# A change to a kernel

A Trainium2 kernel in Tile. Each change is traced through the code before it is run; then its result is given, and at the end why.

## The inputs

From the reference program:

~~~python
D_MODEL = 1024
BATCH = 1
SEQ = 256
DEPTH = 1
N_HEADS = 8
HEAD_DIM = 64
ATTN_WIDTH = N_HEADS * HEAD_DIM
MOBA_BLOCK = 256
MOBA_TOPK = 3
Q_CHUNK = 64
ROPE_THETA = 500000.0
ROT_DIM = HEAD_DIM // 4
CONV_GROUPS = 8
CONV_WIDTH = 512
CONV_K = 3
D_FF = 2816
FFN_CONV_K = 3
GATE_WIDTH = 2 * D_MODEL
IN_WIDTH = 3 * ATTN_WIDTH + 3 * CONV_WIDTH + GATE_WIDTH
DEEPNORM_ALPHA = (2.0 * DEPTH) ** 0.25
DEEPNORM_BETA = (8.0 * DEPTH) ** -0.25
LN_EPS = 1e-5
kernel_name = "hybrid_moba_shortconv_convffn_deepnorm"
_drawn_inputs = setup_inputs
def setup_inputs(seed: int = 0) -> dict:
    key = jax.random.key(seed)
    ks = jax.random.split(key, 16)
    f32 = jnp.float32
    nrm = lambda k, shape, s: jax.random.normal(k, shape, f32) * s
    return {
        "x": jax.random.normal(ks[0], (BATCH, SEQ, D_MODEL), f32),
        "positions": jnp.broadcast_to(jnp.arange(SEQ, dtype=jnp.int32), (BATCH, SEQ)),
        "w_in": nrm(ks[1], (DEPTH, D_MODEL, IN_WIDTH), D_MODEL ** -0.5),
        "b_gate": nrm(ks[2], (DEPTH, GATE_WIDTH), 0.1),
        "w_attn_out": nrm(ks[3], (DEPTH, ATTN_WIDTH, D_MODEL), ATTN_WIDTH ** -0.5),
        "conv_w_mix": nrm(ks[4], (DEPTH, CONV_K, CONV_WIDTH), CONV_K ** -0.5),
        "w_conv_out": nrm(ks[5], (DEPTH, CONV_WIDTH, D_MODEL), CONV_WIDTH ** -0.5),
        "w_o": nrm(ks[6], (DEPTH, D_MODEL, D_MODEL), DEEPNORM_BETA * D_MODEL ** -0.5),
        "ln1_g": 1.0 + nrm(ks[7], (DEPTH, D_MODEL), 0.02),
        "ln1_b": nrm(ks[8], (DEPTH, D_MODEL), 0.02),
        "w_up": nrm(ks[9], (DEPTH, D_MODEL, 2 * D_FF), D_MODEL ** -0.5),
        "conv_w_ffn": nrm(ks[10], (DEPTH, FFN_CONV_K, 2 * D_FF), FFN_CONV_K ** -0.5),
        "w_down": nrm(ks[11], (DEPTH, D_FF, D_MODEL), DEEPNORM_BETA * D_FF ** -0.5),
        "ln2_g": 1.0 + nrm(ks[12], (DEPTH, D_MODEL), 0.02),
        "ln2_b": nrm(ks[13], (DEPTH, D_MODEL), 0.02),
    }
def setup_inputs(seed=0):
    import zlib
    import numpy as np
    out = dict(_drawn_inputs(seed))
    spreads = {}
    factors = {'b_gate': 5.188, 'ln1_g': 2.749, 'ln1_b': 2.867, 'ln2_g': 2.891, 'ln2_b': 2.747}
    for name, (base, spread) in spreads.items():
        noise = np.random.default_rng([zlib.crc32(name.encode()), seed]).standard_normal(out[name].shape)
        drawn = base * np.exp(spread * noise) if base else spread * noise
        out[name] = __import__('jax').numpy.asarray(drawn.astype(out[name].dtype))
    for name, factor in factors.items():
        out[name] = (out[name] * factor).astype(out[name].dtype)
    return out
~~~

## The kernel

This version passes the check below. Parts that the changes do not touch are left out, as marked.

~~~python
import math
from contextlib import ExitStack
import concourse.bass as bass
import concourse.tile as tile
from concourse import mybir
from concourse._compat import with_exitstack
F32 = mybir.dt.float32
F32R = mybir.dt.float32r
BF16 = mybir.dt.bfloat16
I32 = mybir.dt.int32
AF = mybir.ActivationFunctionType
ALU = mybir.AluOpType
P = 128
S = 256
D = 1024
KT = D // P
H = 8
HD = 64
AW = 512
CW = 512
# ... lines 21 to 29 left out
TWO_PI = 6.283185307179586
PI_LO = 3.1415925
MAGIC = 12582912.0
def two_pi_parts(n, bits):
    parts, rest = [], TWO_PI
    for _ in range(n):
        e = math.floor(math.log2(rest))
        q = 2.0 ** (e - bits + 1)
        c = math.floor(rest / q) * q
        parts.append(c)
        rest -= c
# ... lines 41 to 49 stand in the diff
    for c in range(1, GROUPS):
        order.append(("u", c))
        if c in DOWN_AFTER:
            order.append(("d", DOWN_AFTER.index(c)))
    done = sum(kind == "d" for kind, _ in order)
    return order + [("d", d) for d in range(done, GROUPS)]
DOWN_AFTER = (3, 5, 7, 9)
FFN_ORDER = ffn_order()
def plan():
    chunks, units, first = [], [], {}
    def chunk(*us):
        c, off = len(chunks), 0
        chunks.append([])
        for k, n, blocks in us:
            chunks[c].append(len(units))
            units.append((c, off, k, n, blocks))
            off += k * n
        assert off <= CHUNK
    def mark(name):
        first[name] = len(units)
    def cols(w, c0):
# ... lines 71 to 85 stand in the diff
        mark(("g", pr))
        cols("w_in", OFF_G + pr * 256)
    for half in range(2):
        for nm in ("ao", "co"):
            mark((nm, half))
            chunk(*[(4, 256, [(nm, 0, 4, half * 512 + u * 256, half * 512 + u * 256 + 256)]) for u in range(2)])
    mark("wo")
    for k in range(0, 8, 2):
        rows("w_o", k)
    for kind, c in [("u", 0)] + FFN_ORDER:
        mark((kind, c))
        if kind == "d":
            rows("w_dn", 2 * c)
            continue
# ... lines 100 to 104 left out
def transfers(chunks, units):
    out, at = [], 0
# ... lines 107 to 116 left out
def layer_kernel(ctx: ExitStack, tc: tile.TileContext, x, wpack, cpack, ln1_g, ln1_b, ln2_g, ln2_b, out):
    nc = tc.nc
    cst = ctx.enter_context(tc.tile_pool(name="cst", bufs=1))
    big = ctx.enter_context(tc.tile_pool(name="big", bufs=1))
    wp = ctx.enter_context(tc.tile_pool(name="wp", bufs=1))
    tmp = ctx.enter_context(tc.tile_pool(name="tmp", bufs=1))
    psum = ctx.enter_context(tc.tile_pool(name="psum", bufs=4, space=bass.MemoryType.PSUM))
    single = ExitStack()
    ps_pool = single.enter_context(tc.tile_pool(name="ps", bufs=4, space=bass.MemoryType.PSUM))
    ctx.enter_context(tc.manual_schedule())
    def acc_bank(name):
        return psum.tile([P, 512], F32, tag="acc", name=name)
# ... lines 129 to 143 stand in the diff
            t = wp.tile([P, CHUNK], F32, tag="raw", name=f"raw{i}", bufs=RAW_BUFS)
# ... lines 145 to 152 stand in the diff
    def split_start(u):
        issue_dma(units[u]["chunk"] + RAW_BUFS - 1)
        alloc(u, "h", "wh")
        alloc(u, "l", "wl")
    def split_h(u):
        issue_dma(units[u]["chunk"] + RAW_BUFS - 1)
        alloc(u, "h", "wh")
        nc.scalar.activation(units[u]["h"], raw_of(u), AF.Copy)
    def split_l(u):
        alloc(u, "l", "wl")
        nc.vector.tensor_tensor(units[u]["l"], raw_of(u), units[u]["h"].bitcast(F32), op=ALU.subtract)
    def raw_of(u):
        un = units[u]
        k, n = un["shape"]
        return raws[un["chunk"]][:, un["off"]:un["off"] + k * n].rearrange("p (k n) -> p k n", k=k)
    def split_part(u, k0, k1, eng=None):
        un = units[u]
        hl_split(un["h"][:, k0:k1], un["l"][:, k0:k1], raw_of(u)[:, k0:k1], eng)
    def split(u, eng=None):
        if u < len(units) and units[u]["h"] is None:
            split_start(u)
            split_part(u, 0, units[u]["shape"][0], eng)
    def hl_split(h, l, src, eng=None):
        nc.scalar.activation(h, src, AF.Copy)
        (eng or nc.vector).tensor_tensor(l, src, h.bitcast(F32), op=ALU.subtract)
# ... lines 178 to 196 left out
    PCOL = [slice(0, 128), slice(128, 384)]
    neghalf = cst.tile([P, 1], F32, name="neghalf")
    nc.gpsimd.memset(neghalf, -0.5)
    neghalf2 = cst.tile([P, 1], F32, name="neghalf2")
    invf = cst.tile([P, 8], F32, name="invf")
    for i, f in enumerate(INV_FREQ):
        nc.gpsimd.memset(invf[:, i:i + 1], f)
    consts = cst.tile([P, 162], F32, name="consts")
    nc.sync.dma_start(consts, cpack)
    posi = consts[:, 160:162].bitcast(I32)
    xT = big.tile([P, KT, 2, S], F32R, tag="xT", name="xT")
    xh, xl = xT[:, :, 0], xT[:, :, 1]
    def w_ffn(tap, j):
        return consts[:, tap * 44 + j:tap * 44 + j + 1]
    def bias_gate(j):
        return consts[:, 132 + j:133 + j]
# ... lines 213 to 237 stand in the diff
        nc.tensor.matmul(o, al, bh, start=False, stop=stop)
    def unit_rows(u, k0, banks, ah, al, first, last, ts=(0, 1)):
        un = units[u]
        nk = un["shape"][0]
        for t in ts:
            for k in range(nk):
                mm3(banks[t], ah[:, k0 + k, t * P:(t + 1) * P], al[:, k0 + k, t * P:(t + 1) * P],
                    un["h"][:, k, :], un["l"][:, k, :], first and k == 0, last and k == nk - 1)
    def unit_cols(u, o, bh, bl, n0=0):
        un = units[u]
        nk = un["shape"][0]
        for k in range(nk):
            wh, wl = un["h"][:, k, n0:n0 + P], un["l"][:, k, n0:n0 + P]
            nc.tensor.matmul(o, wh, bh[:, k, :], start=k == 0, stop=False)
            nc.tensor.matmul(o, wh, bl[:, k, :], start=False, stop=False)
            nc.tensor.matmul(o, wl, bh[:, k, :], start=False, stop=k == nk - 1)
    def unit_cols_wide(u, bank, b):
        un = units[u]
        nk = un["h"].shape[1]
        for k in range(nk):
            nc.tensor.matmul(bank, un["h"][:, k, :], b[:, k].rearrange("p a s -> p (a s)"), start=k == 0, stop=False)
        for k in range(nk):
            nc.tensor.matmul(bank[:, 0:S], un["l"][:, k, :], b[:, k, 0], start=False, stop=k == nk - 1)
    LA = 4
    cur = {"u": 0}
    def ahead(u):
        for v in range(cur["u"], u + LA + 1):
            split(v)
        cur["u"] = max(cur["u"], u + LA + 1)
# ... lines 267 to 275 stand in the diff
        nc.vector.transpose(out.rearrange("p q g i -> p g q i"), rows.rearrange("p (g q j) -> p g q j", g=4, j=32))
    qk = big.tile([P, 2, 2, AW], F32, tag="rows", name="qk")
    qks = big.tile([P, 2, QUADS, 2, 4, 32], F32, tag="x", name="qks")
    qkT = big.tile([P, 2, KT, S], F32R, tag="b16", name="qkT")
    vpt = big.tile([P, 3584], F32R, tag="c16", name="vpt")
    vp = vpt[:, 0:2048].rearrange("p (t g e d) -> p t g e d", t=2, g=4, e=4)
    PT = vpt[:, 2048:3584].rearrange("p (a j n) -> p a j n", a=2, j=2)
    aT = big.tile([P, 2, 4, S], F32R, tag="d8", name="aT")
    yT = big.tile([P, 2, 4, S], F32R, tag="e8", name="yT")
    TN = {}
    def rope(t):
        xv = qk[:, t].rearrange("p a (h d) -> p (a h) d", d=HD)[:, :, 0:16].rearrange("p h (i f) -> p h i f", i=2)
        a = scratch([P, 16, 2, 8], f"ra{t}")
        b = scratch([P, 16, 2, 8], f"rb{t}")
        co = cs[:, 0, t][:, None, None, :].to_broadcast([P, 16, 2, 8])
        si = cs[:, 1, t][:, None, None, :].to_broadcast([P, 16, 2, 8])
        nc.vector.tensor_tensor(a, xv, co, op=ALU.mult)
        nc.vector.tensor_tensor(b, xv, si, op=ALU.mult)
        nc.vector.tensor_tensor(xv[:, :, 0, :], a[:, :, 0, :], b[:, :, 1, :], op=ALU.subtract)
        nc.vector.tensor_tensor(xv[:, :, 1, :], a[:, :, 1, :], b[:, :, 0, :], op=ALU.add)
    def qk_turn(t):
# ... lines 297 to 312 stand in the diff
        return qkT[:, a, 2 * n:2 * n + 2, :].rearrange("p f (b i) -> p f b i", i=32)
    def qk_high(n):
        nc.scalar.activation(qk_part(0, n), qkl(n), AF.Copy)
    def qk_low(n):
        nc.vector.tensor_tensor(qk_part(1, n), qkl(n), qk_part(0, n).bitcast(F32), op=ALU.subtract)
    SB, SM, PR = {}, {}, {}
    def scores(ps):
        for p in ps:
            SB[p] = [ps_bank(f"s{p}_{j}") for j in range(2)]
        for p in ps:
            for t in range(2):
                n = (t + 1) * P
                for a, b in ((0, 0), (0, 1), (1, 0)):
                    for j in range(2):
                        hs = slice(j * HD, (j + 1) * HD)
                        nc.tensor.matmul(SB[p][j][:, t * 256:t * 256 + n], qkT[hs, a, p, t * P:(t + 1) * P],
                                         qkT[hs, b, 4 + p, 0:n], start=a + b == 0, stop=a == 1)
    def masked(p):
        st = tmp.tile([P, 16], F32, tag="st", name=f"st{p}", bufs=4)
        sm = scratch([P, 2, 384], f"sm{p}", tag="pr", bufs=PR_BUFS)
        for t in range(2):
            for j in range(2):
                nc.vector.tensor_tensor_reduce(
                    out=sm[:, j, PCOL[t]], in0=SB[p][j][:, t * 256:t * 256 + P * (t + 1)], in1=MASK[t], scale=SCALE,
                    scalar=-3.0e38, op0=ALU.add, op1=ALU.max, accum_out=st[:, 2 * t + j:2 * t + j + 1])
        nc.vector.tensor_scalar(st[:, 4:8], st[:, 0:4], -1.0, None, op0=ALU.mult)
        SM[p] = (sm, st)
    def exps(p):
        sm, st = SM[p]
        for t in range(2):
            for j in range(2):
                i = 2 * t + j
                nc.scalar.activation(sm[:, j, PCOL[t]], sm[:, j, PCOL[t]], AF.Exp, bias=st[:, 4 + i:5 + i],
                                     accum_out=st[:, 8 + i:9 + i])
        PR[p] = (sm, st)
    def normalize(p):
        pr, st = PR[p]
        nc.vector.reciprocal(st[:, 12:16], st[:, 8:12])
# ... lines 351 to 360 stand in the diff
    def probs_write(p):
        d = turned.tile([P, QUADS, 192], F32, tag="pt", name=f"pd{p}")
# ... lines 363 to 369 stand in the diff
                              d.rearrange("(b j) q r -> j b q r", b=QUADS)[:, :, q])
        TN["pl", p] = land.rearrange("p b m i -> p m b i")
    def probs_part(a):
        return PT[:, a].rearrange("p j (m b i) -> p (j m) b i", m=3, i=32)
    def probs_high(p):
        nc.scalar.activation(probs_part(0), TN["pl", p], AF.Copy)
    def probs_low(p):
        nc.vector.tensor_tensor(probs_part(1), TN.pop(("pl", p)), probs_part(0).bitcast(F32), op=ALU.subtract)
    def attend(p):
        PR[p, "o"] = [ps_bank(f"av{p}_{j}") for j in range(2)]
        for j in range(2):
            b = PR[p, "o"][j]
            v = [vp[:, t, p, 2 * j:2 * j + 2].rearrange("p e d -> p (e d)") for t in range(2)]
            nc.tensor.matmul(b.rearrange("p (a q) -> p a q", a=2), v[0], PT[:, :, j, 0:256], start=True, stop=False)
            nc.tensor.matmul(b.rearrange("p (a q) -> p a q", a=2)[:, :, 128:256], v[1], PT[:, :, j, 256:384],
                             start=False, stop=True)
    def attend_act(p):
        PR[p, "c"] = scratch([P, 2, S], f"ac{p}")
        for j in range(2):
            hs, ls = slice(j * HD, (j + 1) * HD), slice((1 - j) * HD, (2 - j) * HD)
            nc.scalar.activation(PR[p, "c"][hs, 0], PR[p, "o"][j][hs, S:2 * S], AF.Copy)
            nc.scalar.activation(PR[p, "c"][hs, 1], PR[p, "o"][j][ls, 0:S], AF.Copy)
    def attend_dve(p):
        c = PR[p, "c"]
# ... lines 394 to 447 stand in the diff
                                 start=k == 0 and p == 0, stop=k == KT - 1 and p == 2)
    split_start(1)
    issue_dma(RAW_BUFS - 1)
    nc.vector.tensor_copy(xh[:, 0, :], raws[0][:, 0:S])
# ... lines 452 to 479 stand in the diff
        CB["h"] = [scratch([P, CW], f"ch{t}") for t in range(2)]
        for t in range(2):
            nc.scalar.activation(CB["h"][t], GB["h"][t], AF.Copy)
    def conv_z(t):
        if t == 0:
            CB["s"] = big.tile([P, 2, 2, QUADS, 4, 32], F32, tag="x", name="convs")
        z = CB["h"][t]
        nc.vector.tensor_tensor(z, GB["c"][t], z, op=ALU.mult)
        turn512(CB["s"][:, 0, t], z)
    def conv_b(t):
        turn512(CB["s"][:, 1, t], GB["b"][t])
    def conv_write(n):
        d = turned.tile([2, P, 512], F32, tag="cv", name=f"cvd{n}")
        CB["d", n] = d
        nc.sync.dma_start(d.rearrange("t p n -> p t n"), CB["s"][:, n].rearrange("p t q g i -> p t (q g i)"))
    def conv_read(n):
        if n == 0:
            CB["l"] = big.tile([P, 2, 2 * QUADS, 4, 32], F32, tag="rows", name="convl")
        dv = CB.pop(("d", n)).rearrange("t (b j) (q r) -> j (t b) q r", b=QUADS, q=QUADS)
        for q in range(QUADS):
            nc.sync.dma_start(CB["l"][32 * q:32 * q + 32, n].rearrange("j b g i -> j b (g i)"), dv[:, :, q])
# ... lines 501 to 511 stand in the diff
    def mix_low(h):
        part = [yT[:, a, 2 * h:2 * h + 2].rearrange("p g (b i) -> p g b i", i=32) for a in range(2)]
        nc.vector.tensor_tensor(part[1], CB["l"][:, 0].rearrange("p b g i -> p g b i")[:, 2 * h:2 * h + 2],
                                part[0].bitcast(F32), op=ALU.subtract)
    GB = {}
    gates = None
    def gate(j):
        nc.scalar.activation(gates[:, j % 8, j // 8, :], GB.pop(("s", j)), AF.Sigmoid, bias=bias_gate(j))
    def gate_act(j):
        GB["s", j] = scratch([P, S], f"gs{j}")
# ... lines 522 to 597 stand in the diff
        GB[j] = acc_bank(f"g{j}")
# ... lines 599 to 612 stand in the diff
        nc.gpsimd.dma_start(ln1[:, i, :], bass.AP(tensor=g.tensor, offset=g.offset, ap=[[0, P], [1, D]]))
    mT = big.tile([P, 2, KT, S], F32R, tag="c16", name="mT")
    M = {}
    def mix(i, bank):
        t = scratch([P, 2, S], f"m{i}")
        nc.vector.tensor_tensor(t, gates[:, i], bank.rearrange("p (a t) -> p a t", a=2), op=ALU.mult)
        nc.vector.tensor_tensor(t[:, 0], t[:, 0], t[:, 1], op=ALU.add)
        M[i] = t[:, 0]
    def mix_hl(i):
        hl_split(mT[:, 0, i, :], mT[:, 1, i, :], M.pop(i))
    for half in range(2):
        for e in range(2):
            ua, uc = U[("ao", half)] + e, U[("co", half)] + e
# ... lines 626 to 645 left out
    def norm_first(r, mv, ln, cs):
        nc.vector.scalar_tensor_tensor(r[:, cs], r[:, cs], mv[:, 0:1], ln[:, 0, cs], op0=ALU.subtract, op1=ALU.mult)
    x1 = big.tile([P, 2, D], F32, tag="rows", name="x1")
    x1T = big.tile([P, KT, 2, S], F32R, tag="xT", name="x1T")
    def residual(t, nh, bank, res, r, stats, piece, c0, c1):
        nc.vector.scalar_tensor_tensor(r[:, c0:c1], res[:, t, c0:c1], ALPHA, bank[:, c0 - nh * 512:c1 - nh * 512],
                                       op0=ALU.mult, op1=ALU.add)
        nc.vector.bn_stats(stats[:, piece, :], r[:, c0:c1])
    def norm1(t, r, stats):
        mv = norm_stats(r, stats, 2)
        for c in range(2):
            cc = slice(c * 512, (c + 1) * 512)
            norm_apply(x1[:, t, cc], r[:, cc], mv, ln1[:, 0, cc], ln1[:, 1, cc])
    def wo_rows(k, t, banks, nhs=(0, 1)):
        un = units[U["wo"] + k]
# ... lines 661 to 666 stand in the diff
    for k in range(8):
        for v in range(cur["u"], min(U["wo"] + k + LA + 1, U["u", 0] + 1)):
            split(v)
            cur["u"] = v + 1
        wo_rows(k, 0, banks)
        if k < 2:
            mix_hl(6 + k)
    for nh in range(2):
        residual(0, nh, banks[nh], xr, r1[0], st1[0], nh, nh * 512, nh * 512 + 512)
    norm1(0, r1[0], st1[0])
    nc.scalar.activation(neghalf2, neghalf, AF.Silu)
    banks = [acc_bank(f"o1{nh}") for nh in range(2)]
# ... lines 679 to 684 left out
    def x1_transpose(t, cs=(0, 1)):
# ... lines 686 to 700 left out
    stg = big.tile([P, 2, 2, QUADS, 4, 32], F32, tag="d8", name="stg")
    uts = big.tile([P, 2, 2 * QUADS, 4, 32], F32, tag="x", name="uts")
    UT, FF, DR, reads = {}, {}, {}, {}
    def exchange(c):
        d = turned.tile([2, P, 512], F32, tag="u", name=f"ud{c}")
        UT[c] = uts[:, c % 2]
        DR[c] = d
        TURN.dma_start(d.rearrange("t p n -> p t n"), stg[:, c % 2].rearrange("p t q g i -> p t (q g i)"))
    def collect(c):
        dv = DR.pop(c).rearrange("t (b j) (q r) -> j (t b) q r", b=QUADS, q=QUADS)
        for q in range(QUADS):
            TURN.dma_start(UT[c][32 * q:32 * q + 32].rearrange("j b g i -> j b (g i)"), dv[:, :, q])
    def unit_of(i, a):
        return UT[i // 2][:, :, 2 * a + i % 2, :]
    def conv_act(i, a):
        j = a * NP + i
# ... lines 717 to 723 stand in the diff
                                       op0=ALU.mult, op1=ALU.add)
        nc.vector.scalar_tensor_tensor(rows_of(FF["c", i][:, a]), unit_of(i, a), w_ffn(2, j), rows_of(sec[:, 0:S]),
                                       op0=ALU.mult, op1=ALU.add)
    def glu_act(i):
        FF["s", i] = scratch([P, S], f"fs{i}")
        nc.scalar.activation(FF["s", i], FF["c", i][:, 0], AF.Silu)
    def glu_dve(i):
        FF["f", i] = scratch([P, S], f"ff{i}")
        nc.gpsimd.tensor_tensor(FF["f", i], FF.pop(("s", i)), FF.pop(("c", i))[:, 1], op=ALU.mult)
    def high_act(i):
        nc.scalar.activation(f_tile(i)[:, 0, :], FF["f", i], AF.Copy)
# ... lines 735 to 740 stand in the diff
            for a in range(2):
                pending.append((at, i, 1.0, lambda i=i, a=a: conv_act(i, a), lambda i=i, a=a: conv_dve(i, a)))
            pending.append((at, i, 0.45, lambda i=i: glu_act(i), lambda i=i: glu_dve(i)))
            pending.append((at, i, 0.45, lambda i=i: high_act(i), lambda i=i: low_dve(i)))
    residual(1, 0, banks[0], xr, r1[1], st1[1], 0, 0, 512)
    x1_transpose(0)
    for k in range(4, 8):
        wo_rows(k, 1, banks, (1,))
    residual(1, 1, banks[1], xr, r1[1], st1[1], 1, 512, 1024)
    norm1(1, r1[1], st1[1])
    cur["u"] = U["u", 0] + 4
    u0 = U["u", 0]
# ... lines 753 to 775 left out
    def down(i, ts=(0, 1), nhs=(0, 1)):
        un = units[U["d", i // 2] + i % 2]
# ... lines 778 to 783 left out
    def down_part(i, bank, c):
        un = units[U["d", i // 2] + i % 2]
# ... lines 786 to 795 left out
    def slot(k, budget=1.5):
        if k in reads:
            collect(reads.pop(k))
        items = take(k, budget)
        for item in items:
# ... lines 801 to 808 left out
        for item in items:
# ... lines 810 to 863 left out
def packed(inputs):
# ... lines 865 to 868 left out
    chunks, units, _ = plan()
    rows = np.zeros((len(chunks), P, CHUNK), np.float32)
    for c, off, k, n, blocks in units:
# ... lines 872 to 895 left out
~~~

## The check

Each version is built for the chip and then run in the instruction-level simulator with its race detector on. The run must end, and the outputs must be finite and agree with the reference within bounds. A version can fail by a data race, a semaphore race, a deadlock, NaN or inf, wrong values, a read of memory that it has not written, or a refusal by the build. The simulator fills memory that was never written with NaN and refuses most reads of bytes that still belong to an earlier tile. Tile gives a tile its slot at its first write; tiles of one tag take their slots in the order in which the code first writes them, while other ready work may be reordered; a deadlock over slots is found when the kernel is built. The race detector takes semaphore waits and drains, with what follows from them, as order. Queue order serves between TensorE's matmuls and transposes, except in the row-tile case below; on another engine it does not order a compute instruction's write after an earlier compute instruction's read, whatever the distance. It also counts as data races, when nothing orders them, two engines on one PSUM bank and 32-partition quadrant, reads included; two matmuls from different row tiles of one tiling mode into one bank and quadrant; and two Pool instructions in which different Q7 cores both read or both write the same 16 partitions, the cores being counted from each operand's start partition. A wait on an engine's compute instruction covers its earlier compute instructions. Most reads of SBUF or PSUM bytes last written under another tensor's name are refused, padding included.

## Change 1, to the kernel above

~~~diff
--- before.py
+++ after.py
@@ -41,9 +41,10 @@
     parts.append(rest)
     return parts
 CHUNK = 2048
-PIECES = {0: (0, 256, 768, 1280, 1792), 1: (0, 768, 1792)}
-OFF_B, OFF_C, OFF_H, OFF_G = 3 * AW, 3 * AW + CW, 3 * AW + 2 * CW, 3 * AW + 3 * CW
+PIECES = {0: (0, 256, 768, 1280), 1: (0, 768, 1280)}
+OFF_V, OFF_B, OFF_C, OFF_H, OFF_G = 2 * AW, 3 * AW, 3 * AW + CW, 3 * AW + 2 * CW, 3 * AW + 3 * CW
 TAIL = 8
+DEBUG = True
 GROUPS = NP // 2
 def ffn_order():
     order = []
@@ -71,15 +72,13 @@
         chunk(*[(8, P, [(w, 0, 8, c0 + u * P, c0 + (u + 1) * P)]) for u in range(2)])
     def rows(w, k):
         chunk(*[(1, D, [(w, k + u, k + u + 1, 0, D)]) for u in range(2)])
-    mark("qkv")
+    mark("qk")
     for k in range(KT):
-        chunk((1, S, [("xT", k, k + 1, 0, S)]),
-              (2, 512, [("w_in", k, k + 1, 0, 1024)]),
-              (1, 512, [("w_in", k, k + 1, 1024, 1536)]))
+        chunk((1, S, [("xT", k, k + 1, 0, S)]), (2, 512, [("w_in", k, k + 1, 0, 1024)]))
     def wide(w, c0):
         for half in range(2):
             chunk(*[(2, 512, [(w, k, k + 2, c0, c0 + 512)]) for k in (4 * half, 4 * half + 2)])
-    for off in (OFF_H, OFF_C, OFF_B):
+    for off in (OFF_V, OFF_H, OFF_C, OFF_B):
         mark(off)
         wide("w_in", off)
     for pr in range(8):
@@ -129,15 +128,13 @@
     def ps_bank(name):
         return ps_pool.tile([P, 512], F32, tag="ps", name=name)
     def scratch(shape, name, bufs=None, tag="scr"):
-        return tmp.tile(shape, F32, tag=tag, name=name, bufs=bufs or 7)
-    xr = big.tile([P, 2, D], F32, tag="x", name="xr")
-    RAW_BUFS, HL_BUFS, PR_BUFS = 3, 9, 5
+        return tmp.tile(shape, F32, tag=tag, name=name, bufs=bufs or 6)
+    RAW_BUFS, HL_BUFS, PR_BUFS = 3, 9, 4
     TURN = nc.sync
     chunks, plan_units, U = plan()
     blocks = transfers(chunks, plan_units)
     units = [dict(chunk=c, off=off, shape=(k, n), h=None, l=None) for c, off, k, n, _ in plan_units]
     raws = []
-    XR_CHUNK = 20
     def issue_dma(c):
         while len(raws) <= c and len(raws) < len(chunks):
             i = len(raws)
@@ -145,8 +142,6 @@
             raws.append(t)
             for a, b, off in blocks[i]:
                 nc.sync.dma_start(t[:, a:b], wpack[off:off + P * (b - a)].rearrange("(p n) -> p n", p=P))
-            if i == XR_CHUNK:
-                nc.sync.dma_start(xr, x[0].rearrange("(t p) d -> p t d", p=P))
     def alloc(u, part, tag):
         k, n = units[u]["shape"]
         units[u][part] = wp.tile([P, k, n], F32R, tag=tag, name=f"{tag}{u}", bufs=HL_BUFS)
@@ -213,25 +208,33 @@
     def w_mix(tap, j):
         return consts[:, 148 + tap * 4 + j:149 + tap * 4 + j]
     cs = cst.tile([P, 2, 2, 8], F32, name="cs")
-    def rope_tables():
-        posf = cst.tile([P, 2], F32, name="posf")
-        nc.vector.tensor_copy(posf, posi)
-        ang = cst.tile([P, 2, 8], F32, name="ang")
-        nc.vector.tensor_tensor(ang, posf[:, :, None].to_broadcast([P, 2, 8]),
-                                invf[:, None, :].to_broadcast([P, 2, 8]), op=ALU.mult)
-        n = cst.tile([P, 2, 2, 8], F32, name="nrev")
-        r = cst.tile([P, 2, 2, 8], F32, name="rrem")
-        for f, ph in ((0, 0.25), (1, 0.0)):
-            nc.vector.tensor_scalar(n[:, f], ang, 1.0 / TWO_PI, ph, op0=ALU.mult, op1=ALU.add)
-        nc.vector.tensor_scalar(n, n, MAGIC, MAGIC, op0=ALU.add, op1=ALU.subtract)
+    RT = {}
+    def rope_tables(step):
+        if step == 0:
+            posf = cst.tile([P, 2], F32, name="posf")
+            nc.vector.tensor_copy(posf, posi)
+            RT["a"] = cst.tile([P, 2, 8], F32, name="ang")
+            nc.vector.tensor_tensor(RT["a"], posf[:, :, None].to_broadcast([P, 2, 8]),
+                                    invf[:, None, :].to_broadcast([P, 2, 8]), op=ALU.mult)
+            RT["n"] = cst.tile([P, 2, 2, 8], F32, name="nrev")
+            RT["r"] = cst.tile([P, 2, 2, 8], F32, name="rrem")
+        ang, n, r = RT["a"], RT["n"], RT["r"]
         parts = two_pi_parts(6, 4)
-        for f in range(2):
-            nc.vector.scalar_tensor_tensor(r[:, f], n[:, f], -parts[0], ang, op0=ALU.mult, op1=ALU.add)
-        for c in parts[1:]:
-            nc.vector.scalar_tensor_tensor(r, n, -c, r, op0=ALU.mult, op1=ALU.add)
-        nc.vector.tensor_scalar(r[:, 0], r[:, 0], math.pi / 2, None, op0=ALU.add)
-        nc.vector.tensor_scalar(r, r, PI_LO, -PI_LO, op0=ALU.min, op1=ALU.max)
-        nc.scalar.activation(cs, r, AF.Sin)
+        if step == 0:
+            for f, ph in ((0, 0.25), (1, 0.0)):
+                nc.vector.tensor_scalar(n[:, f], ang, 1.0 / TWO_PI, ph, op0=ALU.mult, op1=ALU.add)
+            nc.vector.tensor_scalar(n, n, MAGIC, MAGIC, op0=ALU.add, op1=ALU.subtract)
+        elif step == 1:
+            for f in range(2):
+                nc.vector.scalar_tensor_tensor(r[:, f], n[:, f], -parts[0], ang, op0=ALU.mult, op1=ALU.add)
+            for c in parts[1:3]:
+                nc.vector.scalar_tensor_tensor(r, n, -c, r, op0=ALU.mult, op1=ALU.add)
+        else:
+            for c in parts[3:]:
+                nc.vector.scalar_tensor_tensor(r, n, -c, r, op0=ALU.mult, op1=ALU.add)
+            nc.vector.tensor_scalar(r[:, 0], r[:, 0], math.pi / 2, None, op0=ALU.add)
+            nc.vector.tensor_scalar(r, r, PI_LO, -PI_LO, op0=ALU.min, op1=ALU.max)
+            nc.scalar.activation(cs, r, AF.Sin)
     def mm3(o, ah, al, bh, bl, start, stop):
         nc.tensor.matmul(o, ah, bh, start=start, stop=False)
         nc.tensor.matmul(o, ah, bl, start=False, stop=False)
@@ -267,9 +270,10 @@
     QUADS = P // 32
     turned = ctx.enter_context(tc.tile_pool(name="turned", bufs=2, space=bass.MemoryType.DRAM))
     taps = [cst.tile([P, 2, S + 1], F32, name=f"tap{r}") for r in range(2)]
-    second = tmp.tile([P, 2, S + 1], F32, tag="z", name="second", bufs=1)
-    for tap in taps + [second]:
+    second = tmp.tile([P, S + 1], F32, tag="z", name="second", bufs=1)
+    for tap in taps:
         nc.gpsimd.memset(tap[:, :, 0:1], 0.0)
+    nc.gpsimd.memset(second[:, 0:1], 0.0)
     def rows_of(x):
         return x.rearrange("p (b i) -> p b i", i=32)
     def turn512(out, rows):
@@ -297,16 +301,14 @@
         for a in range(2):
             turn512(qks[:, t, :, a], qk[:, t, a])
     def qk_write(t):
-        d = turned.tile([P, QUADS, 256], F32, tag="qk", name=f"qkd{t}")
-        TN["qk", t] = d
-        nc.sync.dma_start(d, qks[:, t].rearrange("p q a g i -> p q (a g i)"))
-    def qk_read(t):
         if t == 0:
-            TN["qkl"] = big.tile([P, 2, QUADS, KT, 32], F32, tag="rows", name="qkl")
-        land, d = TN["qkl"], TN.pop(("qk", t))
+            TN["qkd"] = turned.tile([2, P, QUADS, 256], F32, tag="qk", name="qkd", bufs=1)
+        nc.sync.dma_start(TN["qkd"][t], qks[:, t].rearrange("p q a g i -> p q (a g i)"))
+    def qk_read():
+        land = TN["qkl"] = big.tile([P, 2, QUADS, KT, 32], F32, tag="rows", name="qkl")
         for q in range(QUADS):
-            nc.sync.dma_start(land[32 * q:32 * q + 32, t].rearrange("j b f i -> j b (f i)"),
-                              d.rearrange("(b j) q r -> j b q r", b=QUADS)[:, :, q])
+            nc.sync.dma_start(land[32 * q:32 * q + 32].rearrange("j t b f i -> j (t b) (f i)"),
+                              TN["qkd"].rearrange("t (b j) q r -> j (t b) q r", b=QUADS)[:, :, q])
     def qkl(n):
         return TN["qkl"].rearrange("p t b f i -> p f (t b) i")[:, 2 * n:2 * n + 2]
     def qk_part(a, n):
@@ -351,10 +353,10 @@
         for t in range(2):
             for j in range(2):
                 i = 2 * t + j
-                nc.vector.tensor_scalar(pr[:, j, PCOL[t]], pr[:, j, PCOL[t]], st[:, 12 + i:13 + i], None, op0=ALU.mult)
+                nc.gpsimd.tensor_scalar(pr[:, j, PCOL[t]], pr[:, j, PCOL[t]], st[:, 12 + i:13 + i], None, op0=ALU.mult)
     def probs_turn(p):
-        pr = PR.pop(p)[0]
-        stg = scratch([P, QUADS, 6, 32], f"ps{p}", tag="pr", bufs=PR_BUFS)
+        pr = PR[p][0]
+        stg = scratch([P, QUADS, 6, 32], f"ps{p}", tag="ps", bufs=2)
         nc.vector.transpose(stg.rearrange("p q m i -> p m q i"),
                             pr.rearrange("p j n -> p (j n)").rearrange("p (m q i) -> p m q i", q=QUADS, i=32))
         TN["ps", p] = stg
@@ -363,7 +365,7 @@
         TN["pd", p] = d
         nc.sync.dma_start(d, TN.pop(("ps", p)).rearrange("p q m i -> p q (m i)"))
     def probs_read(p):
-        land = scratch([P, QUADS, 6, 32], f"pl{p}", tag="pr", bufs=PR_BUFS)
+        land = PR.pop(p)[0].rearrange("p j n -> p (j n)").rearrange("p (b m i) -> p b m i", b=QUADS, i=32)
         d = TN.pop(("pd", p))
         for q in range(QUADS):
             nc.sync.dma_start(land[32 * q:32 * q + 32].rearrange("j b m i -> j b (m i)"),
@@ -394,54 +396,67 @@
         for j in range(2):
             hs = slice(j * HD, (j + 1) * HD)
             nc.vector.tensor_tensor(c[hs, 0], PR[p, "o"][j][hs, 0:S], c[hs, 0], op=ALU.add)
-        nc.vector.tensor_tensor(c[:, 0], c[:, 0], c[:, 1], op=ALU.add)
+        nc.gpsimd.tensor_tensor(c[:, 0], c[:, 0], c[:, 1], op=ALU.add)
     def attend_high(p):
         nc.scalar.activation(aT[:, 0, p, :], PR[p, "c"][:, 0], AF.Copy)
     def attend_low(p):
         nc.vector.tensor_tensor(aT[:, 1, p, :], PR.pop((p, "c"))[:, 0], aT[:, 0, p, :].bitcast(F32), op=ALU.subtract)
-    after, pending = {}, []
-    QK_LATE = 6
-    def at(k, f, *a):
-        after.setdefault(k, []).append((f, a))
-    def item(k, who, cost, act, dve, *a, then=None):
-        pending.append((k, who, cost, (lambda: act(*a)) if act else None, (lambda: dve(*a)) if dve else None, then))
-    def take(k, budget):
-        out, used = [], set()
-        for it in list(pending):
-            if budget > 0 and it[0] <= k and it[1] not in used:
-                used.add(it[1])
-                out.append(it)
-                pending.remove(it)
-                budget -= it[2]
-        return out
+    tasks, ended, pending = [], {}, []
+    QK_LATE = 3
+    def task(name, needs, act=None, dve=None, cost=0.0, pe=None):
+        tasks.append((name, needs, act, dve, cost, pe))
+    def step(k, budget, ahead):
+        now, more = [], True
+        while more:
+            more = False
+            for t in list(tasks):
+                name, needs, act, dve, cost, pe = t
+                if any(n not in ended or ended[n] + lag > k for n, lag in needs):
+                    continue
+                if not pe and cost and (budget <= 0 or cost > budget + 0.3):
+                    continue
+                tasks.remove(t)
+                ended[name] = k
+                if DEBUG: print("SLOT", k, name, round(budget, 2))
+                budget -= cost
+                more = True
+                if pe:
+                    pe()
+                else:
+                    now.append(t)
+                break
+        for t in now:
+            if t[2]:
+                t[2]()
+        ahead(k)
+        for t in now:
+            if t[3]:
+                t[3]()
     def evac_rows(i, banks):
         for t in range(2):
             nc.scalar.activation(qk[:, t, i, :], banks[t], AF.Copy)
-    def evac_v(banks):
-        for t in range(2):
-            src = banks[t].rearrange("p (g e d) -> p g e d", g=4, e=2)
-            nc.scalar.activation(vp[:, t, :, 0:4:3], src, AF.Copy)
-            nc.vector.tensor_tensor(vp[:, t, :, 1:3], src, vp[:, t, :, 0:4:3].bitcast(F32), op=ALU.subtract)
-    C0 = U[OFF_H]
+    def v_high(t):
+        nc.scalar.activation(vp[:, t, :, 0:4:3], GB["v"][t].rearrange("p (g e d) -> p g e d", g=4, e=2), AF.Copy)
+    def v_low(t):
+        nc.vector.tensor_tensor(vp[:, t, :, 1:3], GB["v"][t].rearrange("p (g e d) -> p g e d", g=4, e=2),
+                                vp[:, t, :, 0:4:3].bitcast(F32), op=ALU.subtract)
+    C0 = U[OFF_V]
     def x_split(k):
         issue_dma(k + RAW_BUFS - 1)
         hl_split(xh[:, k, :], xl[:, k, :], raws[k][:, 0:S])
-    def qkv_split(k):
+    def qk_split(k):
         if k < KT:
             x_split(k)
-            u = U["qkv"] + 3 * k + 1
+            u = U["qk"] + 2 * k + 1
             if k < 3:
                 split_start(u)
                 split_part(u, 0, 1)
                 split_part(u, 1, 2)
             split(u)
-            split(u + 1)
-    def qkv_weights(k, m):
-        ua, ub = (units[U["qkv"] + 3 * k + 1 + e] for e in range(2))
-        return (ub["h"][:, 0, :], ub["l"][:, 0, :]) if m == 2 else (ua["h"][:, m, :], ua["l"][:, m, :])
-    banks = [[acc_bank(f"{m}{t}") for t in range(2)] for m in "qk"] + [[ps_bank(f"v{t}") for t in range(2)]]
-    def qkv_passes(k, m, ts, ps):
-        wh, wl = qkv_weights(k, m)
+    banks = [[acc_bank(f"{m}{t}") for t in range(2)] for m in "qk"]
+    def qk_passes(k, m, ts, ps):
+        un = units[U["qk"] + 2 * k + 1]
+        wh, wl = un["h"][:, m, :], un["l"][:, m, :]
         for t in ts:
             for p in ps:
                 nc.tensor.matmul(banks[m][t], (xl if p == 2 else xh)[:, k, t * P:(t + 1) * P], wl if p == 1 else wh,
@@ -452,28 +467,23 @@
     nc.vector.tensor_tensor(xl[:, 0, :], raws[0][:, 0:S], xh[:, 0, :].bitcast(F32), op=ALU.subtract)
     w0, wh0, wl0 = raw_of(1), units[1]["h"], units[1]["l"]
     nc.vector.tensor_copy(wh0[:, 0], w0[:, 0])
-    qkv_passes(0, 0, (0, 1), (0, 2))
+    qk_passes(0, 0, (0, 1), (0, 2))
     nc.vector.tensor_tensor(wl0[:, 0], w0[:, 0], wh0[:, 0].bitcast(F32), op=ALU.subtract)
-    qkv_passes(0, 0, (0, 1), (1,))
+    qk_passes(0, 0, (0, 1), (1,))
     split_part(1, 1, 2)
-    qkv_passes(0, 1, (0, 1), (0, 2, 1))
-    split(2)
-    qkv_passes(0, 2, (0, 1), (0, 2, 1))
-    qkv_split(1)
-    qkv_split(2)
+    qk_passes(0, 1, (0, 1), (0, 2, 1))
+    qk_split(1)
+    qk_split(2)
     for k in range(1, KT):
-        for m in range(3):
-            if k >= KT - 2 and m < 2:
+        for m in range(2):
+            if k >= KT - 2:
                 split(C0 + 2 * (k - KT + 2) + m)
-            qkv_passes(k, m, (0, 1), (0, 1, 2))
+            qk_passes(k, m, (0, 1), (0, 1, 2))
             if k == KT - 1:
-                if m < 2:
-                    evac_rows(m, banks[m])
-                else:
-                    evac_v(banks[m])
-        qkv_split(k + 2)
-        if k == 2:
-            rope_tables()
+                evac_rows(m, banks[m])
+        qk_split(k + 2)
+        if 2 <= k < 5:
+            rope_tables(k - 2)
     cur["u"] = C0 + 4
     CB = {}
     def conv_h_act():
@@ -501,11 +511,11 @@
     def mix_act(g):
         nc.scalar.activation(rows_of(taps[g % 2][:, 0, 1:S + 1]), CB["l"][:, 0, :, g], AF.Copy, scale=w_mix(0, g))
     def mix_dve(g):
-        z, sec = CB["l"][:, 0, :, g], second[:, g % 2]
+        z, sec = CB["l"][:, 0, :, g], second
         nc.vector.scalar_tensor_tensor(rows_of(sec[:, 1:S + 1]), z, w_mix(1, g), rows_of(taps[g % 2][:, 0, 0:S]),
                                        op0=ALU.mult, op1=ALU.add)
         nc.vector.scalar_tensor_tensor(z, z, w_mix(2, g), rows_of(sec[:, 0:S]), op0=ALU.mult, op1=ALU.add)
-        nc.vector.tensor_tensor(z, z, CB["l"][:, 1, :, g], op=ALU.mult)
+        nc.gpsimd.tensor_tensor(z, z, CB["l"][:, 1, :, g], op=ALU.mult)
     def mix_high(h):
         nc.scalar.activation(yT[:, 0, 2 * h:2 * h + 2].rearrange("p g (b i) -> p g b i", i=32),
                              CB["l"][:, 0].rearrange("p b g i -> p g b i")[:, 2 * h:2 * h + 2], AF.Copy)
@@ -522,76 +532,68 @@
         nc.scalar.activation(GB["s", j], GB[j][:, S:2 * S], AF.Copy)
     def gate_dve(j):
         nc.vector.tensor_tensor(GB["s", j], GB.pop(j)[:, 0:S], GB["s", j], op=ALU.add)
-    def qk_turned(k):
-        at(k + 1, qk_write, 0)
-        at(k + 1, qk_write, 1)
-        at(k + 3, qk_read, 0)
-        at(k + 3, qk_read, 1)
-        for n in (0, 2, 1, 3):
-            item(k + QK_LATE + n % 2, ("qk", n), 0.75, qk_high, qk_low, n, then=(qk_ready, n))
-    def qk_ready(k, n):
-        if n >= 2:
-            h = n - 2
-            at(k + 2 if h == 0 else max(k + 2, TN["s0"] + 3), scores, (2 * h, 2 * h + 1))
-            k = k + 2 if h == 0 else max(k + 2, TN["s0"] + 3)
-            TN["s0"] = k
-            for p in (2 * h, 2 * h + 1):
-                item(k + 1, ("p", p), 1.6, None, masked, p)
-                item(k + 2, ("p", p), 0.3, exps, None, p)
-                item(k + 3, ("p", p), 1.0, None, normalize, p)
-                item(k + 3, ("p", p), 0.9, None, probs_turn, p, then=(probs_turned, p))
-    def probs_turned(k, p):
-        at(k + 1, probs_write, p)
-        at(k + 3, probs_read, p)
-        item(max(k + 5, TN.get("att", 0) + 2), ("p", p), 0.9, probs_high, probs_low, p, then=(probs_ready, p))
-    def probs_ready(k, p):
-        TN["att"] = k + 1
-        at(k + 1, attend, p)
-        item(k + 2, ("p", p), 1.3, attend_act, attend_dve, p)
-        item(k + 2, ("p", p), 0.4, attend_high, attend_low, p)
-    def conv_z_turned(k):
-        at(k + 1, conv_write, 0)
-        at(k + 3, conv_read, 0)
-    def conv_b_turned(k):
-        at(k + 1, conv_write, 1)
-        at(k + 3, conv_read, 1)
-        for g in range(4):
-            item(k + 5, "y", 1.2, mix_act, mix_dve, g)
-        for h in range(2):
-            item(k + 5, "y", 0.7, mix_high, mix_low, h)
+    def rope_turn(t):
+        rope(t)
+        qk_turn(t)
+        qk_write(t)
+    def load_x():
+        TN["x"] = big.tile([P, 2, D], F32, tag="x", name="xr")
+        nc.sync.dma_start(TN["x"], x[0].rearrange("(t p) d -> p t d", p=P))
+    for j in range(16):
+        task(("gs", j), [(("g", j), 1)] + ([(("gs", j - 1), 0)] if j else []), lambda j=j: gate_act(j), lambda j=j: gate_dve(j), 0.35)
+        task(("gg", j), [(("gs", j), 1)] + ([(("gg", j - 1), 0)] if j else [("s1", 0)]), lambda j=j: gate(j))
     for t in range(2):
-        item(0, "rope", 0.8, None, rope, t)
-        item(0, "rope", 0.8, None, qk_turn, t, then=(qk_turned,) if t else None)
-    item(4, "h", 0.1, conv_h_act, None)
+        task(("v", t), [("gv", 1)], lambda t=t: v_high(t), lambda t=t: v_low(t), 0.7)
+        task(("rope", t), [("start", t)], None, lambda t=t: rope_turn(t), 1.8)
+    task("qkr", [(("rope", 1), 2)], pe=qk_read)
+    for n in (0, 2, 1, 3):
+        task(("qk", n), [("qkr", QK_LATE)], lambda n=n: qk_high(n), lambda n=n: qk_low(n), 0.75)
+    task("ch", [("gh", 1)], conv_h_act, None, 0.1)
     for t in range(2):
-        item(8, "z", 1.4, None, conv_z, t, then=(conv_z_turned,) if t else None)
+        task(("z", t), [("gc", 1), ("ch", 1)], None, lambda t=t: conv_z(t), 1.3)
+    task("zw", [(("z", 1), 1)], pe=lambda: conv_write(0))
+    task("zr", [("zw", 2), (("qk", 0), 0), (("qk", 1), 0), (("qk", 2), 0), (("qk", 3), 0)], pe=lambda: conv_read(0))
     for t in range(2):
-        item(12, "b", 0.7, None, conv_b, t, then=(conv_b_turned,) if t else None)
+        task(("b", t), [("gb", 1), (("z", 1), 0)], None, lambda t=t: conv_b(t), 0.7)
+    task("bw", [(("b", 1), 1)], pe=lambda: conv_write(1))
+    task("br", [("bw", 2), ("zr", 0)], pe=lambda: conv_read(1))
+    task("x", [("br", 1)], pe=load_x)
+    task("s0", [(("qk", 0), 2), (("qk", 2), 2), (("v", 0), 1), (("v", 1), 1)], pe=lambda: scores((0, 1)))
+    task("s1", [(("qk", 1), 2), (("qk", 3), 2), (("m", 0), 1), (("m", 1), 1)], pe=lambda: scores((2, 3)))
+    for p in range(4):
+        task(("m", p), [(f"s{p // 2}", 1)], None, lambda p=p: masked(p), 1.5)
+        task(("e", p), [(("m", p), 1)], lambda p=p: exps(p), None, 0.2)
+        task(("n", p), [(("e", p), 1)], None, lambda p=p: normalize(p), 0.2)
+        task(("pt", p), [(("n", p), 2)], None, lambda p=p: probs_turn(p), 0.9)
+        task(("pw", p), [(("pt", p), 1)], pe=lambda p=p: probs_write(p))
+        task(("pr", p), [(("pw", p), 2)], pe=lambda p=p: probs_read(p))
+        task(("ph", p), [(("pr", p), 2)] + ([(("at", p - 1), 0)] if p else []), lambda p=p: probs_high(p), lambda p=p: probs_low(p), 0.9)
+        task(("at", p), [(("ph", p), 1), (("m", p % 2 + 2), 1)] + ([(("ad", p - 2), 1)] if p > 1 else []), pe=lambda p=p: attend(p))
+        task(("ad", p), [(("at", p), 1)], lambda p=p: attend_act(p), lambda p=p: attend_dve(p), 0.9)
+        task(("ah", p), [(("ad", p), 1)], lambda p=p: attend_high(p), lambda p=p: attend_low(p), 0.4)
+    for g in range(4):
+        task(("y", g), [("br", 2)], lambda g=g: mix_act(g), lambda g=g: mix_dve(g), 0.9)
+    for h in range(2):
+        task(("yh", h), [(("y", 2 * h), 1), (("y", 2 * h + 1), 1)], lambda h=h: mix_high(h), lambda h=h: mix_low(h), 0.7)
     done = {"h": cur["u"] - C0, "l": cur["u"] - C0}
-    def mid_slot(k, budget=1.6):
-        for f, a in after.pop(k, []):
-            f(*a)
-        items = take(k, budget)
-        for it in items:
-            if it[3]:
-                it[3]()
+    def mid_ahead(k):
         while done["h"] < min(k + LA + 2, MID):
             split_h(C0 + done["h"])
             done["h"] += 1
         while done["l"] < min(k + LA + 1, MID):
             split_l(C0 + done["l"])
             done["l"] += 1
-        for it in items:
-            if it[4]:
-                it[4]()
-            if it[5]:
-                it[5][0](k, *it[5][1:])
+    def mid_slot(k, budget=1.5):
+        step(k, budget, mid_ahead)
+    ended["start"] = 0
     MID = U[("ao", 0)] + 4 - C0
-    for nm, off in (("h", OFF_H), ("c", OFF_C), ("b", OFF_B)):
-        GB[nm] = [acc_bank(f"{nm}{t}") for t in range(2)]
+    for nm, off in (("v", OFF_V), ("h", OFF_H), ("c", OFF_C), ("b", OFF_B)):
+        GB[nm] = [(ps_bank if nm == "v" else acc_bank)(f"{nm}{t}") for t in range(2)]
         for c in range(4):
             u = U[off] + c
             unit_rows(u, 2 * c, GB[nm], xh, xl, c == 0, c == 3)
+            if c == 3:
+                ended["g" + nm] = u - C0
             mid_slot(u - C0)
     for j in range(16):
         u = U[("g", 0)] + j
@@ -599,14 +601,13 @@
         unit_cols_wide(u, GB[j], xT)
         if j == 0:
             gates = big.tile([P, 8, 2, S], F32, tag="b16", name="gates")
-        pending.insert(0, (u - C0 + 1, "gs", 0.35, lambda j=j: gate_act(j), lambda j=j: gate_dve(j), None))
-        pending.insert(1, (u - C0 + 2, "g", 0.0, lambda j=j: gate(j), None, None))
+        ended["g", j] = u - C0
         mid_slot(u - C0)
     k = U[("ao", 0)] - C0
-    while pending or after:
+    while tasks:
         mid_slot(k)
         k += 1
-    assert not after, after
+        assert k < 60, [t[0] for t in tasks]
     cur["u"] = C0 + MID
     ln1 = big.tile([P, 2, D], F32, tag="d8", name="ln1")
     for i, g in enumerate((ln1_g, ln1_b)):
@@ -661,6 +662,7 @@
         for nh in nhs:
             mm3(banks[nh], mT[:, 0, k, t * P:(t + 1) * P], mT[:, 1, k, t * P:(t + 1) * P],
                 un["h"][:, 0, nh * 512:(nh + 1) * 512], un["l"][:, 0, nh * 512:(nh + 1) * 512], k == 0, k == 7)
+    xr = TN["x"]
     r1 = [xr[:, t] for t in range(2)]
     st1 = [tmp.tile([P, 4, 6], F32, tag="stats", name=f"stats{t}", bufs=2) for t in range(2)]
     banks = [acc_bank(f"o0{nh}") for nh in range(2)]
@@ -717,7 +719,7 @@
         nc.scalar.activation(rows_of(taps[i % 2][:, a, 1:S + 1]), unit_of(i, a), AF.Copy, scale=w_ffn(0, j))
     def conv_dve(i, a):
         j = a * NP + i
-        first, sec = taps[i % 2][:, a], second[:, a]
+        first, sec = taps[i % 2][:, a], second
         if a == 0:
             FF["c", i] = scratch([P, 2, S], f"fc{i}", tag="pr", bufs=PR_BUFS)
         nc.vector.scalar_tensor_tensor(rows_of(sec[:, 1:S + 1]), unit_of(i, a), w_ffn(1, j), rows_of(first[:, 0:S]),
@@ -735,6 +737,15 @@
     def low_dve(i):
         ft = f_tile(i)
         nc.vector.tensor_tensor(ft[:, 1, :], FF.pop(("f", i)), ft[:, 0, :].bitcast(F32), op=ALU.subtract)
+    def take(k, budget):
+        out, used = [], set()
+        for item in list(pending):
+            if budget > 0 and item[0] <= k and item[1] not in used:
+                used.add(item[1])
+                out.append(item)
+                pending.remove(item)
+                budget -= item[2]
+        return out
     def release(c, at):
         for e in range(2):
             i = 2 * c + e
~~~

### Trace

1. Hunks in diff order.
 - `PIECES`, `OFF_V`, `DEBUG`: chunks 0 to 7 shrink to 256 + 1024 columns.
 - `plan`: mark `"qk"`, two units per chunk; V becomes a `wide` group.
 - `scratch` 7→6, `PR_BUFS` 5→4; `xr` leaves the top and `issue_dma`.
 - `rope_tables` becomes three steps.
 - `second` becomes `[P, S+1]`.
 - `qk_write`/`qk_read`: one DRAM tile `qkd`.
 - `normalize` on gpsimd; `probs_turn` tag "ps"; `probs_read` lands in the `sm` tile.
 - `attend_dve` and `mix_dve`: one gpsimd op each.
 - Scheduler: `task`/`step` replaces `at`/`item`; V banks move to the V group; `load_x` is a task.
 - `xr = TN["x"]`; conv `second`; `take` moves down.

2. Plan indices. Each early chunk holds 256 + 2·512 = 1280 columns, matching the last `PIECES` bound. Unit 2k is x, unit 2k+1 is w, so `U["qk"] + 2 * k + 1` is right and `raw_of(1)` is off 256, k=2. C0 = 16. V is slots 0–3, H 4–7, C 8–11, B 12–15, gates 16–31, MID = 36. `split(C0 + 2*(k-KT+2) + m)` at k=6,7 splits units 16–19, so `cur["u"] = C0 + 4` agrees. `qk_split(7)` is emitted at the end of trip k=5, before chunk 8 is split; three raw slots suffice.

3. Space. scr loses 2048 bytes, pr loses 3072, `second` loses about 1024 padded; tag "ps" adds 2·3072 = 6144. The sum is about zero, and PSUM stays 4 + 4 banks.

4. Slot schedule, budget 1.5, a costed task needing `cost <= budget + 0.3`. Slot 0: `rope` 0, with 1.8 against 1.5 + 0.3; the double sum rounds to 1.8, so it runs. Slot 1: rope 1. Slot 3: `qkr`. Slot 4: v0, v1. Slot 6: qk 0, 2. Slot 7: qk 1, 3. Slot 8: `ch`, `s0`. Slot 9: m0. Slot 10: e0, m1. Slot 11: `s1`, n0, e1. Slot 12: z0, n1. Slot 13: z1. Slot 14: `zw`, pt0. Slot 15: pw0, pt1. Slot 16: `zr`, pw1, b0, b1. Slot 17: gs0, `bw`, pr0.

5. Does m2 starve? From slot 17 each slot first pays 0.35 for `gs`, leaving 1.15; 1.5 > 1.45, so m2 waits through slot 32. It runs at 33, at0 and ph1 at 34, m3 at 38, at1 at 39, at2 about 43, at3 about 48, the final `ah` about 50. `assert k < 60` holds. The delay itself costs only time.

6. Does that delay lock the acc banks or scr? h0/h1 are copied at slot 8, before B's first matmul at 12. c0/c1 are read at 12 and 13, before g0 at 16. b0/b1 are read at 16, before g2 at 18. Each gs follows its g by one slot. `gg` needs `s1`, ended at 11, so gg(j) follows gs(j) by one slot and only two or three scr tiles live. The first gates write replaces `qkT` (b16) after `s1`'s matmuls. No cycle here.

7. PSUM tag "ps". v0, v1, then four score banks: `s0` needs both v tasks one slot earlier, so their reads precede it. `s1` needs m0 and m1; at0 needs m2, at1 needs m3, at2 needs ad0, at3 needs ad1. Every taking of banks follows the emitted reads of the old ones. `v_low` also reads `vp` high parts written by `v_high`, so ACT and DVE are ordered on each bank.

8. Can a lag of 0 emit a DMA before its readers? `zr` names the qk tasks with lag 0 and `pe` work runs before the slot's `dve`. qk ends at 7 and `zr` runs at 16, so `convl` replaces `qkl` after `qk_low`. `ph` after `at` with lag 0 is safe: `at` is pe and emits first.

9. Tags "x" and "rows". Order on x: `qks`, `convs` (slot 12, after `qk_write(1)` at 1), `xr` (slot 20, after `bw` at 17), `uts`. On rows: `qk`, `qkl` (slot 3), `convl` (16), `x1`. All first writes come after the last reads in code.

10. `qkd` shapes. In `"t (b j) q r -> j (t b) q r"`, t's stride is 128·1024 and b's 32·1024 with count 4, so they merge. Destination is `j (t b) (f i)` with f·i = 256. Four reads cover all 128 partitions, so `qk_low` reads only written bytes.

11. `probs_read` into the `sm` tile: 2·384 = 768 = 4·6·32. `PR.pop(p)` comes after `probs_turn`; later users take `PR[p, "o"]` and `PR[p, "c"]`. The DMA overwrites what the DVE transpose read; Tile tracks that within one tile, and the DMA source passes through `ps` and DRAM, each after the transpose. The name stays the same, so ownership holds. Four sm tiles have four pr slots.

12. New gpsimd operands: `pr`, `st`, `c`, `z`, `CB["l"]` are all SBUF, fp32. All start at partition 0, so no Q7 core meets another's 16 partitions. The PSUM read in `attend_dve` stays on vector.

13. `second` has one row; successive taps serialise on it under Tile's tracking. Column 0 is memset, columns 1..S are written before `sec[:, 0:S]` is read, and nothing writes column 0 again. `rope_tables` runs at k=2,3,4 with the parts split 0–2, 3–6 over its last two steps, all seven used, before the rope at slot 0.

14. Tail: `take` is defined before slots are taken and keeps the five-field items. In the FFN at most a few `fc` tiles live from conv to glu, within four. The mix peak against six scr tiles sits partly in left-out lines; the printed `mix_hl(6 + k)` shows a lag of two tiles.

15. Weighing: no step led to a failure. The riskiest new access is the landing DMA into `sm`, closed by the transpose→`ps`→DRAM chain and one tile name; next is the starved m2, closed by `s1` at slot 11. The remaining doubt is scr at six in unseen lines. The forecast is a pass.

Verdict before the run: it passes the check (chance of passing: 77 in 100).

### Result

The version passed the check.

## Why change 1 passed

A near version deadlocked:

~~~text
DeadlockException: Deadlock detected!
Tile g0_819 (needed by I-820, InstMatmult from kernel.py::260) is waiting for a slot of tag 'acc' of pool 'psum' (bufs=4); all of that tag's slots are held by b0_713, b1_714, c0_556, c1_557.
Tile raw22_946 (needed by I-947, InstDMACopy from kernel.py::143) is waiting for a slot of tag 'raw' of pool 'wp' (bufs=3); all of that tag's slots are held by raw19_759, raw20_806, raw21_876.
If the tiles on a line above must be live at the same time, raise bufs= for their tag or give some of them another tag.
  line 901, in kernel: with tile.TileContext(nc) as tc:
~~~

From that version to this one (the hunks that bear on the fault; 2 others are left out):

~~~diff
--- before.py
+++ after.py
@@ -547,4 +549,14 @@
     for n in (0, 2, 1, 3):
         task(("qk", n), [("qkr", QK_LATE)], lambda n=n: qk_high(n), lambda n=n: qk_low(n), 0.75)
+    task("ch", [("gh", 1)], conv_h_act, None, 0.1)
+    for t in range(2):
+        task(("z", t), [("gc", 1), ("ch", 1)], None, lambda t=t: conv_z(t), 1.3)
+    task("zw", [(("z", 1), 1)], pe=lambda: conv_write(0))
+    task("zr", [("zw", 2), (("qk", 0), 0), (("qk", 1), 0), (("qk", 2), 0), (("qk", 3), 0)], pe=lambda: conv_read(0))
+    for t in range(2):
+        task(("b", t), [("gb", 1), (("z", 1), 0)], None, lambda t=t: conv_b(t), 0.7)
+    task("bw", [(("b", 1), 1)], pe=lambda: conv_write(1))
+    task("br", [("bw", 2), ("zr", 0)], pe=lambda: conv_read(1))
+    task("x", [("br", 1)], pe=load_x)
     task("s0", [(("qk", 0), 2), (("qk", 2), 2), (("v", 0), 1), (("v", 1), 1)], pe=lambda: scores((0, 1)))
     task("s1", [(("qk", 1), 2), (("qk", 3), 2), (("m", 0), 1), (("m", 1), 1)], pe=lambda: scores((2, 3)))
@@ -560,14 +572,4 @@
         task(("ad", p), [(("at", p), 1)], lambda p=p: attend_act(p), lambda p=p: attend_dve(p), 0.9)
         task(("ah", p), [(("ad", p), 1)], lambda p=p: attend_high(p), lambda p=p: attend_low(p), 0.4)
-    task("ch", [("gh", 1)], conv_h_act, None, 0.1)
-    for t in range(2):
-        task(("z", t), [("gc", 1), ("ch", 1)], None, lambda t=t: conv_z(t), 1.3)
-    task("zw", [(("z", 1), 1)], pe=lambda: conv_write(0))
-    task("zr", [("zw", 2), (("qk", 0), 0), (("qk", 1), 0), (("qk", 2), 0), (("qk", 3), 0)], pe=lambda: conv_read(0))
-    for t in range(2):
-        task(("b", t), [("gb", 1), (("z", 1), 0)], None, lambda t=t: conv_b(t), 0.7)
-    task("bw", [(("b", 1), 1)], pe=lambda: conv_write(1))
-    task("br", [("bw", 2), ("zr", 0)], pe=lambda: conv_read(1))
-    task("x", [("br", 1)], pe=load_x)
     for g in range(4):
         task(("y", g), [("br", 2)], lambda g=g: mix_act(g), lambda g=g: mix_dve(g), 0.9)
~~~

The weak place is the `acc` tag with four slots. `c0`, `c1`, `b0`, `b1` fill it, and `g0`, whose matmul is emitted before slot 16's tasks, needs c0's slot. It is freed only by `conv_z`: z0 emitted by slot 15 stands before g0's matmul, and z1 emitted by slot 16 stands before g1's.

`step` scans `tasks` in list order against a budget of 1.5. Here `task(("z", t), ...)` stands before the score tasks: z0 takes 1.3 at slot 12, z1 1.3 at slot 13, and the 1.5-cost `("m", 2)` starves instead.

The near version lists the same conv tasks after the score loop. Recounted by hand, m2 takes slot 12, pt0 and e2 slot 13, pt1 and n2 slot 14, m3 slot 15; each leaves under the 1.0 that z needs (1.3 less 0.3). So g0's matmul, I-820, is emitted with c0, c1, b0, b1 all held, as the message says. From slot 17 `gate_act`/`gate_dve` of g0 precede z in the queues and depend on g0: likely the closing of the cycle. `raw22` is likely secondary, its splits queued behind. The debug print is inert.

The deciding rule, that a first write waits until the slot's old tile is released, comes from the message; the emission order comes from the code.

On a chip. No chip run of this version is shown, and a pass in the simulator leaves that open.

The trace in hindsight. Step 6 decided it, with step 4's slots: c0/c1 read at 12 and 13, g0 at 16; both recount correctly. Step 5's tail is one slot early: "at3 about 48, the final `ah` about 50". pt3 misses slot 42, since 0.6 + 0.3 rounds below 0.9, and runs at 43; pw3 is 44, pr3 46, ph3 48, at3 49, ad3 50, ah3 51. The assert at 60 still holds. Step 5's "The delay itself costs only time" is true of m2, but the trace did not say that the same starvation falling on z would deadlock. Step 14 rested on left-out lines for the mix and feed-forward peaks; the pass settles that doubt, and step 3's space sum.

To carry over. When a greedy list-order scheduler decides emission, recount which task the budget starves, and check that every reader freeing a pool slot is emitted before any work in its own queue that is, or depends on, the later tile's first write.
